# A change to a kernel

A Trainium2 kernel in Tile. Each change is traced through the code before it is run; then its result is given, and at the end why.

## The inputs

From the reference program:

~~~python
D_MODEL = 1024
BATCH = 1
SEQ = 256
DEPTH = 2
N_MIXERS = 3
D_PLE = 256
NORM_EPS = 1e-6
Q_BLOCK = 128
NEG_INF = -1e30
MLA_HEADS = 16
MLA_Q_RANK = 384
MLA_KV_RANK = 256
MLA_NOPE = 64
MLA_ROPE = 32
MLA_V = 64
ROPE_THETA = 10000.0
DIL_PATTERNS = ((128, 1), (512, 4), (2048, 16))
DIL_GROUPS = len(DIL_PATTERNS)
DIL_HEADS = 16
DIL_HEAD_DIM = 64
REL_BUCKETS = 32
REL_MAX_DIST = 2048
FOX_HEADS = 16
FOX_HEAD_DIM = 64
D_FF = -(-8 * D_MODEL // (3 * 256)) * 256
kernel_name = 'hybrid_mla_dilated_fox_trunk'
_drawn_inputs = setup_inputs
def setup_inputs(seed: int = 0) -> dict:
    key = jax.random.key(seed)
    ks = jax.random.split(key, 20)
    f32 = jnp.float32
    n_a, n_b, n_c = (len(range(m, DEPTH, N_MIXERS)) for m in range(N_MIXERS))
    def dense(k, shape):
        return jax.random.normal(k, shape, f32) * shape[-2] ** -0.5
    def gain(k, shape):
        return 1.0 + 0.1 * jax.random.normal(k, shape, f32)
    x = jax.random.normal(ks[0], (BATCH, SEQ, D_MODEL), f32)
    p = jax.random.normal(ks[1], (DEPTH, BATCH, SEQ, D_PLE), f32)
    offsets = jax.random.randint(ks[2], (BATCH, 1), 0, 4096, jnp.int32)
    positions = (offsets + jnp.arange(SEQ, dtype=jnp.int32)[None, :]).astype(jnp.int32)
    norm_g = gain(ks[3], (DEPTH, 4, D_MODEL))
    ffn_w_in = dense(ks[4], (DEPTH, D_MODEL, 2 * D_FF))
    ffn_w_out = dense(ks[5], (DEPTH, D_FF, D_MODEL))
    ple_w_proj = dense(ks[6], (DEPTH, D_PLE, D_MODEL))
    ple_w_gate = dense(ks[7], (DEPTH, D_MODEL, D_MODEL))
    rel_bias = 0.5 * jax.random.normal(ks[8], (REL_BUCKETS, DIL_GROUPS * DIL_HEADS), f32)
    mla_w_a = dense(ks[9], (n_a, D_MODEL, MLA_Q_RANK + MLA_KV_RANK + MLA_ROPE))
    mla_q_norm = gain(ks[10], (n_a, MLA_Q_RANK))
    mla_kv_norm = gain(ks[11], (n_a, MLA_KV_RANK))
    mla_w_uq = dense(ks[12], (n_a, MLA_Q_RANK, MLA_HEADS * (MLA_NOPE + MLA_ROPE)))
    mla_w_ukv = dense(ks[13], (n_a, MLA_KV_RANK, MLA_HEADS * (MLA_NOPE + MLA_V)))
    mla_w_o = dense(ks[14], (n_a, MLA_HEADS * MLA_V, D_MODEL))
    dil_w_qkv = dense(ks[15], (n_b, D_MODEL, DIL_GROUPS * 3 * DIL_HEADS * DIL_HEAD_DIM))
    dil_w_o = dense(ks[16], (n_b, DIL_HEADS * DIL_HEAD_DIM, D_MODEL))
    fox_w_qkvf = dense(ks[17], (n_c, D_MODEL, 3 * FOX_HEADS * FOX_HEAD_DIM + FOX_HEADS))
    fox_b_f = jax.random.uniform(ks[18], (n_c, FOX_HEADS), f32, 1.0, 5.0)
    fox_w_o = dense(ks[19], (n_c, FOX_HEADS * FOX_HEAD_DIM, D_MODEL))
    return {'x': x, 'p': p, 'positions': positions, 'norm_g': norm_g,
            'ffn_w_in': ffn_w_in, 'ffn_w_out': ffn_w_out,
            'ple_w_proj': ple_w_proj, 'ple_w_gate': ple_w_gate, 'rel_bias': rel_bias,
            'mla_w_a': mla_w_a, 'mla_q_norm': mla_q_norm, 'mla_kv_norm': mla_kv_norm,
            'mla_w_uq': mla_w_uq, 'mla_w_ukv': mla_w_ukv, 'mla_w_o': mla_w_o,
            'dil_w_qkv': dil_w_qkv, 'dil_w_o': dil_w_o,
            'fox_w_qkvf': fox_w_qkvf, 'fox_b_f': fox_b_f, 'fox_w_o': fox_w_o}
def setup_inputs(seed=0):
    import zlib
    import numpy as np
    out = dict(_drawn_inputs(seed))
    spreads = {}
    factors = {}
    for name, (base, spread) in spreads.items():
        noise = np.random.default_rng([zlib.crc32(name.encode()), seed]).standard_normal(out[name].shape)
        drawn = base * np.exp(spread * noise) if base else spread * noise
        out[name] = jnp.asarray(drawn.astype(out[name].dtype))
    for name, factor in factors.items():
        out[name] = (out[name] * factor).astype(out[name].dtype)
    return out
~~~

## The kernel

This version passes the check below. Parts that the changes do not touch are left out, as marked.

~~~python
import math
from contextlib import ExitStack
import numpy as np
import concourse.bass as bass
import concourse.tile as tile
from concourse import mybir
from concourse._compat import with_exitstack
F32 = mybir.dt.float32
F32R = mybir.dt.float32r
I32 = mybir.dt.int32
AF = mybir.ActivationFunctionType
ALU = mybir.AluOpType
T = 256
D = 1024
KT = 8
FF = 2816
NF = FF // 128
HEADS = 16
EPS = 1e-6
NEG = -1e30
NG = 3
DIL = (1, 4, 16)
SPAN = (128, 128, 128)
INV = [1.0, 0.5623413324356079, 0.3162277638912201, 0.17782793939113617, 0.10000000149011612,
       0.05623413249850273, 0.03162277489900589, 0.017782794311642647, 0.009999999776482582,
       0.005623413249850273, 0.003162277629598975, 0.0017782794311642647, 0.0010000000474974513,
       0.000562341301701963, 0.0003162277571391314, 0.00017782794020604342]
MLA_SCALE = 96 ** -0.5
DIL_SCALE = 64 ** -0.5
C_ID = 0
# ... lines 31 to 42 stand in the diff
def weight_plan(a):
    def tiles(w):
        k, n = w.shape
        return w.reshape(k // 128, 128, n).transpose(1, 0, 2)
# ... lines 47 to 50 left out
    out = []
    def square(tag, w):
        t = tiles(w)
        for c in range(4):
            out.append((tag + "_ko", flat(t[:, 2 * c:2 * c + 2, :512])))
        for o in range(4, 8):
            out.append((tag + "_ki", flat(t[:, :, o * 128:(o + 1) * 128])))
    def ple(i, o0):
        out.append(("proj", flat(tiles(a["ple_w_proj"][i])[:, :, o0 * 128:(o0 + 4) * 128])))
    def ffn(i):
        win = tiles(a["ffn_w_in"][i])
# ... lines 62 to 64 left out
        first = np.concatenate([*gu(0), *gu(1)], axis=2)
# ... lines 66 to 79 left out
    first = np.concatenate([wa[:, :, 384:640], rope, rope, rope, rope], axis=2)
# ... lines 81 to 104 left out
    for j in range(HEADS // 2):
        if j == 0:
            first = np.concatenate([qk(0, 0, 0), qk(0, 1, 0), qk(1, 0, 0), qk(1, 1, 0)], axis=2)
# ... lines 108 to 116 left out
    ple(1, 0)
    ffn(1)
    return out
def plan_units(widths):
# ... lines 121 to 138 stand in the diff
        for u, (i, n, w, off) in enumerate(self.units):
            c = 0
            for k in range(n):
                self.unit_of[i + k] = (u, c)
                c += widths[i + k]
        self.raw = {}
        self.loaded = 0
# ... lines 146 to 152 stand in the diff
            return
        u = self.loaded
        i, n, w, off = self.units[u]
        t = self.pool.tile([128, 2048], F32, tag="raw", bufs=self.NRAW, name=f"raw{u}")
        src = bass.AP(tensor=self.dram.tensor, offset=self.dram.offset + off, ap=[[w, 128], [1, w]])
        self.nc.sync.dma_start(t[:, :w], src)
        self.raw[u] = t
        self.loaded += 1
    def prep(self):
        i = self.prepped
        u, c = self.unit_of[i]
        while self.loaded <= u:
            self.load()
        w = self.widths[i]
# ... lines 167 to 178 stand in the diff
            self.prep()
    def next(self, tag, ahead=None, keep=False):
        i = self.cur
        assert self.tags[i] == tag, (i, self.tags[i], tag)
        if not keep:
            self.live = i
        self.top_up(self.ahead if ahead is None else ahead)
        self.cur += 1
        return self.tiles.pop(i)
class Bank:
    def __init__(self, t):
        self.t = t
        self.fresh = True
    def first(self):
# ... lines 193 to 205 stand in the diff
        return f"{s}_{uid[0]}"
    def sb(tag, shape, dt=F32, bufs=1, pool=None):
        return (pool or main).tile(shape, dt, tag=tag, bufs=bufs, name=nm(tag))
# ... lines 209 to 232 stand in the diff
    flip = cst[:, C_J:C_J + 128]
# ... lines 234 to 252 stand in the diff
            self.acc = sb("acc", [128, T], bufs=2)
        def add(self, src, eng):
            if self.n == 0:
                A.activation(self.acc, src, AF.Square)
            else:
                s = sb("sq", [128, T], bufs=3)
                A.activation(s, src, AF.Square)
                if self.n == 1:
                    V.scalar_tensor_tensor(self.acc, self.acc, D * EPS / 128, s, op0=ALU.add, op1=ALU.add)
                else:
                    eng.tensor_tensor(self.acc, self.acc, s, op=ALU.add)
            self.n += 1
    def colsum(b, acc, c0=0):
        for t in range(2):
            mm(b, b.t[:, c0 + t:c0 + t + 1], acc[:, t * 128:(t + 1) * 128], ones)
    def powcol(src, tag="rcol"):
        r = sb(tag, [128, 2], bufs=2)
        V.tensor_copy(r, src)
        G.tensor_tensor(r, r, mhalf, op=ALU.pow)
        return r
    def bcast(b, r, idm, c0=256):
# ... lines 274 to 313 stand in the diff
            for o in range(2):
                for k in range(2):
                    c = k * 512 + (2 * q + o) * 128
                    mm3(b, b.t[:, o * T:(o + 1) * T], ch[0][:, c:c + 128], ch[1][:, c:c + 128],
# ... lines 318 to 335 stand in the diff
            ch = ws.next("wa_ko", ahead=3)
        for o in range(3):
# ... lines 338 to 360 stand in the diff
            A.activation(x_[0][:, tl + k], src, AF.Copy, scale=cst[:, gcol + k:gcol + k + 1])
            V.scalar_tensor_tensor(x_[1][:, tl + k], src, cst[:, gcol + k:gcol + k + 1],
                                   x_[0][:, tl + k].bitcast(F32), op0=ALU.mult, op1=ALU.subtract)
# ... lines 364 to 366 left out
            else:
                A.activation(s, src, AF.Square)
                V.tensor_add(acc_, acc_, s)
    ckv = (sb("ckvh", [128, 2, T], F32R, pool=mp), sb("ckvl", [128, 2, T], F32R, pool=mp))
    cq = (sb("cqh", [128, 3, T], F32R, pool=mp), sb("cql", [128, 3, T], F32R, pool=mp))
    acckv = sb("acckv", [128, T], pool=mp)
# ... lines 373 to 388 stand in the diff
    colsum(bs2, acckv)
    pw2 = sb("pw2", [128, 2])
    V.tensor_mul(pw2, pw, pw)
    def second(s2, n):
        v = sb("v2", [128, 2], bufs=2)
        V.scalar_tensor_tensor(v, s2, 1024.0 / n, pw2, op0=ALU.mult, op1=ALU.mult)
        V.tensor_scalar(v, v, EPS, None, op0=ALU.add)
        r = powcol(v, "r2")
        V.scalar_tensor_tensor(r, r, 32.0, pw, op0=ALU.mult, op1=ALU.mult)
        return r
    rkv = second(bs2.t[:, 0:2], 256)
# ... lines 400 to 423 stand in the diff
        for o in range(4):
            if o % 2 == 0:
                bu.append(bank())
            for k in range(2):
                w0 = k * 512 + o * 128
                mm3(bu[-1], bu[-1].t[:, (o % 2) * T:(o % 2 + 1) * T], ch[0][:, w0:w0 + 128],
                    ch[1][:, w0:w0 + 128], ckv[0][:, k], ckv[1][:, k])
            if o == 0 and c == 0:
                V.tensor_copy(rbkv, bcast(bs2, rkv, ident))
            if o == 1 and c == 0:
# ... lines 434 to 439 stand in the diff
                    hd = 8 * c + 4 * (o // 2) + s
                    V.tensor_mul(k96[0:64, hd:hd + 3:2, :], src,
                                 rbkv[s * 64:(s + 1) * 64, None, :].to_broadcast([64, 2, T]))
    vt = sb("yg", [128, KT, T]).rearrange("p a b -> p (a b)").rearrange("p (t n) -> p t n", t=2)
    for c in range(2):
        ch = ws.next("uv")
        for t in range(2):
            b = bank()
            for k in range(2):
                sl = slice(t * 128, (t + 1) * 128)
# ... lines 450 to 459 stand in the diff
        a2 = sb("u2", [128, T], pool=mp, bufs=2)
        V.tensor_mul(a1, qr, cos)
        V.tensor_mul(a2, b.t[:, T:], sin)
        for s in range(4):
            G.tensor_tensor(q96[64:96, 4 * c + s, :], a1[s * 32:(s + 1) * 32], a2[s * 32:(s + 1) * 32], op=ALU.add)
    for c in range(4):
        if c % 2 == 0:
            ch = ws.next("uqr")
# ... lines 468 to 474 left out
        if len(rots) > 1:
            pc, pqr, pb = rots.pop(0)
            mm(pb, pb.t[:, T:], rotm, pqr)
            rope_finish(pc, pqr, pb)
    uqc = [None]
    def uq_nope(j):
        if j % 2 == 0:
            uqc[0] = ws.next("uqn")
        ch = uqc[0]
        b = bank()
        for k in range(3):
# ... lines 486 to 514 stand in the diff
        p = mP.pop(hd)
        for c in range(3):
            PE.transpose(b.t[:, c * 128:(c + 1) * 128], p[:, c * 128:(c + 1) * 128], ident)
        pt = sb("mpt", [128, 384], bufs=2, pool=mp)
        A.activation(pt, b.t[:, :384], AF.Copy)
        mPT[hd] = pt
    ot = new_x()
    def m_av(hd):
# ... lines 523 to 526 left out
        pt = mPT.pop(hd)
# ... lines 528 to 535 left out
    for st_ in range(HEADS + 3):
        if st_ < HEADS:
            m_score(st_)
            if st_ % 2 == 0 and st_ // 2 + 1 < HEADS // 2:
                uq_nope(st_ // 2 + 1)
        if 0 <= st_ - 2 < HEADS:
# ... lines 542 to 554 stand in the diff
        proj = sb("proj", [128, KT, T], pool=fp)
        pf = sb("pf", [128, 2, T], pool=fp)
        nc.gpsimd.dma_start(pf, pT[i])
        px = (sb("ph", [128, 2, T], F32R, pool=fp), sb("pl", [128, 2, T], F32R, pool=fp))
# ... lines 559 to 568 stand in the diff
            if k % 2 == 0:
                ch = ws.next("w_in_ko")
            for f in range(2):
                for o in range(2):
                    c = (k % 2) * 512 + (2 * f + o) * 128
# ... lines 574 to 582 stand in the diff
                gb[f] = bank()
            c = ws.next("w_u" if o else "w_g")
            for k in range(KT):
                mm3(gb[f], gb[f].t[:, o * T:(o + 1) * T], c[0][:, k * 128:(k + 1) * 128],
                    c[1][:, k * 128:(k + 1) * 128], x[0][:, k], x[1][:, k])
        def act(f):
# ... lines 589 to 595 left out
            uh = sb("uh", [128, T], F32R, bufs=5, pool=fp)
            ul = sb("ul", [128, T], F32R, bufs=5, pool=fp)
            A.activation(uh, sg, AF.Copy)
# ... lines 599 to 606 stand in the diff
        half(2, 1)
        V.tensor_copy(rbs, bcast(bst, r, ident32))
        for f in range(3):
            act(f)
        for f in range(3, NF):
            half(f, 0)
            half(f, 1)
            if f - 3 < NF - 4:
# ... lines 615 to 617 left out
                u.pop(f - 3)
            act(f)
        last = []
# ... lines 621 to 646 stand in the diff
        if k == 0:
            x1[0] = new_x()
            x1[1] = Acc()
# ... lines 650 to 674 stand in the diff
                                       ap=[[1, 128], [384, 6], [1, T]]))
        return t
    biases = {0: load_bias(0), 1: load_bias(1)}
    x, acc = x1
# ... lines 679 to 681 left out
    def qk_evac(j, g, b):
        V.tensor_mul(dQK[j][:, g, 0].rearrange("p (t i) -> p t i", t=2)[:, :, ::-1],
                     b.t[:, :T].rearrange("p (t i) -> p t i", t=2), rbd.rearrange("p (t i) -> p t i", t=2))
        V.tensor_mul(dQK[j][:, g, 1], b.t[:, T:], rbd)
# ... lines 686 to 702 left out
    def d_score(j, s):
        r = slice(s * 64, (s + 1) * 64)
        b0 = bank("A")
        b1 = psum.tile([128, 4, T], F32, tag="B2", bufs=1, name=nm("ds"))
        for g in range(NG):
            q, k = dQK[j][r, g, 0, :], dQK[j][r, g, 1, :]
            mm(b0, b0.t[:, g * 128:(g + 1) * 128], q[:, 0:128], k[:, 0:128])
            PE.matmul(b1[:, g, :], q[:, 128:256], k, start=g != 1, stop=True, skip_group_check=True)
        p = sb("dpr", [128, 1152], pool=dp, bufs=2)
# ... lines 712 to 718 stand in the diff
                               op0=ALU.add, op1=ALU.min, accum_out=st[:, 0:1])
        V.tensor_tensor_reduce(out=f1, in0=b1[:, 0:3, :].rearrange("p g k -> p (g k)"),
                               in1=bt[:, 3 * s:3 * s + 3, :].rearrange("p g k -> p (g k)"),
                               scale=-DIL_SCALE, scalar=3e38, op0=ALU.add, op1=ALU.min, accum_out=st[:, 1:2])
        A.activation(f0, f0, AF.Exp, bias=st[:, 0:1], scale=-1.0, accum_out=st[:, 2:3])
        A.activation(f1, f1, AF.Exp, bias=st[:, 1:2], scale=-1.0, accum_out=st[:, 3:4])
# ... lines 725 to 728 left out
        if s == 1 and j + 2 < HEADS // 2:
            biases[j + 2] = load_bias(j + 2)
    def d_trans(j, s):
        p = dP.pop((j, s))
        pt = sb("dpt", [128, NG, 384], pool=dp, bufs=2)
        for g in range(NG):
            b = bank()
            PE.transpose(b.t[:, 0:128], p[:, g * 128:(g + 1) * 128], flip)
            for c in range(2):
                PE.transpose(b.t[:, (c + 1) * 128:(c + 2) * 128],
                             p[:, 384 + g * T + c * 128:384 + g * T + (c + 1) * 128], flip)
            if g == 1:
                V.tensor_copy(pt[:, g], b.t[:, 0:384])
            else:
                A.activation(pt[:, g], b.t[:, 0:384], AF.Copy)
        dPT[j, s] = pt
    def d_av(j, s, ot):
        if s == 0:
            dO[j] = psum.tile([128, 512], F32, tag="C", bufs=1, name=nm("do"))
        o = dO[j][s * 64:(s + 1) * 64, :T]
        pt = dPT.pop((j, s))
        for g in range(NG):
            c = slice(g * 128 + s * 64, g * 128 + (s + 1) * 64)
            PE.matmul(o, dV[j][:, 0, c], pt[:, g, 0:256], start=g == 0, stop=False, skip_group_check=True)
            PE.matmul(o[:, 128:256], dV[j][:, 1, c], pt[:, g, 256:384], start=False, stop=g == NG - 1,
                      skip_group_check=True)
        if s:
            A.activation(ot[0][:, j], dO[j][:, :T], AF.Copy)
            V.tensor_sub(ot[1][:, j], dO[j][:, :T], ot[0][:, j].bitcast(F32))
# ... lines 758 to 773 stand in the diff
            for k in range(KT):
                if k % 2 == 0:
                    ch = ws.next("qk_ko")
# ... lines 777 to 784 left out
            qk_tile(b2_, 1)
            V.tensor_copy(rbd, bcast(bst, r, ident32))
            ot = new_x()
            for g, b in enumerate((b0, b1, b2_)):
                qk_evac(0, g, b)
        else:
            for g in range(NG):
# ... lines 792 to 830 stand in the diff
    large = 16 + (np.log(n / 16) / math.log(2048 / 16) * 16).astype(np.int64)
    return np.where(dist < 16, dist, np.minimum(large, 31))
def shape_constants():
    c = np.zeros((128, C_G), np.float32)
    p = np.arange(128)
    c[:, C_ID:C_ID + 128] = np.eye(128)
    c[:, C_ID32:C_ID32 + 128] = 32.0 * np.eye(128)
    m = np.arange(128)
    low = m % 32 < 16
    c[(m + 16)[low], C_ROT + m[low]] = -1.0
    c[(m - 16)[~low], C_ROT + m[~low]] = 1.0
    c[:, C_MASK + 128:C_MASK + 256] = np.where(p[None, :] <= p[:, None], 0.0, NEG)
    c[:, C_INV] = np.asarray(INV, np.float32)[p % 16]
    c[:, C_HPI] = math.pi / 2
# ... lines 845 to 859 stand in the diff
    a = {k: np.asarray(v) for k, v in inputs.items()}
    plan = weight_plan(a)
    tags = [t for t, _ in plan]
    widths = [w.shape[1] for _, w in plan]
    units, total = plan_units(widths)
    wts = np.empty(total, np.float32)
    for i, n, w, off in units:
        v = wts[off:off + 128 * w].reshape(128, w)
        c = 0
# ... lines 869 to 887 stand in the diff
           for n, v in arrays.items()]
    out = nc.dram_tensor("out_0", (D, T), F32, kind="ExternalOutput").ap()
    with tile.TileContext(nc) as tc:
# ... lines 891 to 893 left out
~~~

## The check

Each version is built for the chip and then run in the instruction-level simulator with its race detector on. The run must end, and the outputs must be finite and agree with the reference within bounds. A version can fail by a data race, a semaphore race, a deadlock, NaN or inf, wrong values, a read of memory that it has not written, or a refusal by the build. The simulator fills memory that was never written with NaN and refuses most reads of bytes that still belong to an earlier tile. Tile gives a tile its slot at its first write; tiles of one tag take their slots in the order in which the code first writes them, while other ready work may be reordered; a deadlock over slots is found when the kernel is built.

## Change 1, to the kernel above

~~~diff
--- before.py
+++ after.py
@@ -31,12 +31,12 @@
 C_ID32 = 128
 C_ROT = 256
 C_MASK = 384
-C_INV = 640
-C_HPI = 641
-C_ONE = 642
-C_MH = 643
-C_J = 645
-C_G = C_J + 128
+C_J = 640
+C_INV = C_J + 128
+C_HPI = C_INV + 1
+C_ONE = C_HPI + 1
+C_MH = C_ONE + 1
+C_G = C_MH + 2
 C_QN = C_G + 64
 C_KVN = C_QN + 3
 C_N = C_KVN + 2
@@ -121,18 +121,23 @@
     units, i, off = [], 0, 0
     while i < len(widths):
         n, w = 1, widths[i]
-        while i + n < len(widths) and w + widths[i + n] <= 2048:
+        while i >= 4 and i + n < len(widths) and w + widths[i + n] <= 2048:
             w += widths[i + n]
             n += 1
         units.append((i, n, w, off))
         off += 128 * w
         i += n
     return units, off
+def order(tc, later, earlier):
+    tc.add_manual_dep(later.ins, earlier.ins.name,
+                      mybir.DependencyInfo(mybir.DependencyClass.NoSync, mybir.DependencyReason.DATA),
+                      reason="order")
 class Stream:
     NRAW = 3
     NHL = 7
-    def __init__(self, nc, pool, dram, tags, widths):
-        self.nc, self.pool, self.dram = nc, pool, dram
+    def __init__(self, tc, pool, dram, tags, widths):
+        self.tc, self.nc, self.pool, self.dram = tc, tc.nc, pool, dram
+        self.behind = {}
         self.tags, self.widths = tags, widths
         self.units, _ = plan_units(widths)
         self.unit_of = {}
@@ -146,7 +151,7 @@
         self.prepped = 0
         self.cur = 0
         self.live = 0
-        self.ahead = 5
+        self.ahead = 1
         self.tiles = {}
     def load(self):
         if self.loaded == len(self.units):
@@ -167,12 +172,19 @@
         src = self.raw[u][:, c:c + w]
         h = self.pool.tile([128, 1024], F32R, tag="wh", bufs=self.NHL, name=f"wh{i}")
         l = self.pool.tile([128, 1024], F32R, tag="wl", bufs=self.NHL, name=f"wl{i}")
-        self.nc.scalar.activation(h[:, :w], src, AF.Copy)
-        self.nc.vector.tensor_sub(l[:, :w], src, h[:, :w].bitcast(F32))
+        a = self.nc.scalar.activation(h[:, :w], src, AF.Copy)
+        v = self.nc.vector.tensor_sub(l[:, :w], src, h[:, :w].bitcast(F32))
+        if i in self.behind:
+            ea, ev = self.behind.pop(i)
+            order(self.tc, a, ea)
+            order(self.tc, v, ev)
         self.tiles[i] = (h, l)
         self.prepped += 1
         if i + 1 < len(self.widths) and self.unit_of[i + 1][0] != u:
             self.load()
+    def hold(self, i, act, vec):
+        assert i >= self.prepped, (i, self.prepped)
+        self.behind[i] = (act, vec)
     def top_up(self, ahead):
         n = len(self.widths)
         while self.prepped < min(n, self.live + self.NHL, self.cur + 1 + ahead):
@@ -193,13 +205,12 @@
         f, self.fresh = self.fresh, False
         return f
 @with_exitstack
-def trunk(ctx: ExitStack, tc: tile.TileContext, tags, widths, wts, xT, pT, positions, consts,
-          rel, onehot, rmask, out):
+def trunk(ctx: ExitStack, tc: tile.TileContext, tags, widths, wts, xT, x2, pT, positions, consts,
+          rel, onehot, out):
     nc = tc.nc
     main = ctx.enter_context(tc.tile_pool(name="main", bufs=1))
     psum = ctx.enter_context(tc.tile_pool(name="psum", bufs=1, space=bass.MemoryType.PSUM))
     dpool = ctx.enter_context(tc.tile_pool(name="dscr", bufs=1, space=bass.MemoryType.DRAM))
-    ctx.enter_context(tc.manual_schedule())
     uid = [0]
     def nm(s):
         uid[0] += 1
@@ -209,24 +220,70 @@
     def bank(tag="in"):
         return Bank(psum.tile([128, 512], F32, tag=tag, bufs=4 if tag == "in" else 1, name=nm("ps" + tag)))
     V, A, G, PE = nc.vector, nc.scalar, nc.gpsimd, nc.tensor
-    ws = Stream(nc, main, wts, tags, widths)
+    ws = Stream(tc, main, wts, tags, widths)
     def mm(b, o, lhsT, rhs, stop=True):
         PE.matmul(o, lhsT, rhs, start=b.first(), stop=stop, skip_group_check=True)
     def mm3(b, o, wh, wl, xh, xl):
         mm(b, o, wh, xh, False)
         mm(b, o, wh, xl, False)
         mm(b, o, wl, xh, True)
+    mla = ExitStack()
+    mp = mla.enter_context(tc.tile_pool(name="mla", bufs=1))
     cst = sb("cst", [128, C_N])
     h = sb("h", [128, KT, T])
-    nc.scalar.dma_start(cst, consts)
-    for c in range(4):
-        nc.scalar.dma_start(h[:, 2 * c:2 * c + 2, :],
-                            bass.AP(tensor=xT.tensor, offset=xT.offset + c * 2 * T, ap=[[KT * T, 128], [1, 2 * T]]))
+    dma = nc.sync.dma_start
+    def load_x(k, n):
+        dma(h[:, k:k + n, :], bass.AP(tensor=xT.tensor, offset=xT.offset + k * T, ap=[[KT * T, 128], [1, n * T]]))
+    def gain(i, n, k):
+        c = C_G + (i * 4 + n) * 8 + k
+        return cst[:, c:c + 1]
+    def new_x():
+        return sb("xh", [128, KT, T], F32R, bufs=2), sb("xl", [128, KT, T], F32R, bufs=2)
+    def split(k, x, g):
+        if g is None:
+            a = A.activation(x[0][:, k], h[:, k], AF.Copy)
+            v = V.tensor_sub(x[1][:, k], h[:, k], x[0][:, k].bitcast(F32))
+        else:
+            a = A.activation(x[0][:, k], h[:, k], AF.Copy, scale=g)
+            v = V.scalar_tensor_tensor(x[1][:, k], h[:, k], g, x[0][:, k].bitcast(F32),
+                                       op0=ALU.mult, op1=ALU.subtract)
+        return a, v
+    posi = sb("posi", [128, T], I32, pool=mp)
+    dma(cst[:, C_INV:], consts[:, C_INV:])
+    dma(posi, bass.AP(tensor=positions.tensor, offset=positions.offset, ap=[[0, 128], [1, T]]))
+    load_x(0, 2)
     ws.load()
-    mla = ExitStack()
-    mp = mla.enter_context(tc.tile_pool(name="mla", bufs=1))
-    posi = sb("posi", [128, T], I32, pool=mp)
-    nc.gpsimd.dma_start(posi, bass.AP(tensor=positions.tensor, offset=positions.offset, ap=[[0, 128], [1, T]]))
+    load_x(2, 2)
+    ws.load()
+    load_x(4, 4)
+    ws.load()
+    oh = sb("q96", [128, HEADS * T], pool=mp)
+    rl = sb("rl", [33, NG * HEADS], pool=mp)
+    xt = sb("yg", [128, KT, T]).rearrange("p a b -> p (a b)").rearrange("p (t n) -> p t n", t=2)
+    nc.gpsimd.memset(rl[32:33, :], 1.0)
+    cos = sb("cos", [128, T], pool=mp)
+    sin = sb("sin", [128, T], pool=mp)
+    ang = sb("ang", [128, T], pool=mp)
+    kf = sb("kf", [128, T], pool=mp)
+    V.tensor_copy(ang, posi)
+    V.tensor_scalar(ang, ang, cst[:, C_INV:C_INV + 1], None, op0=ALU.mult)
+    V.tensor_scalar(kf, ang, 1.0 / (2 * math.pi), 12582912.0, op0=ALU.mult, op1=ALU.add)
+    V.tensor_scalar(kf, kf, -12582912.0, None, op0=ALU.add)
+    V.scalar_tensor_tensor(ang, kf, -6.25, ang, op0=ALU.mult, op1=ALU.add)
+    V.scalar_tensor_tensor(ang, kf, -17.0 / 512, ang, op0=ALU.mult, op1=ALU.add)
+    V.scalar_tensor_tensor(ang, kf, -(2 * math.pi - 6.25 - 17.0 / 512), ang, op0=ALU.mult, op1=ALU.add)
+    V.scalar_tensor_tensor(kf, ang, -1.0, ang, op0=ALU.mult, op1=ALU.max)
+    A.activation(sin, ang, AF.Sin, scale=0.5)
+    A.activation(cos, kf, AF.Sin, scale=-0.5, bias=cst[:, C_HPI:C_HPI + 1])
+    x = new_x()
+    for k in range(KT):
+        split(k, x, gain(0, 0, k))
+        if k in (1, 3):
+            ws.prep()
+    dma(cst[:, :C_INV], consts[:, :C_INV])
+    dma(xt, x2)
+    dma(oh[0:33, 0:NG * 384], onehot)
+    dma(rl[0:32, :], rel)
     ident = cst[:, C_ID:C_ID + 128]
     ident32 = cst[:, C_ID32:C_ID32 + 128]
     rotm = cst[:, C_ROT:C_ROT + 128]
@@ -234,19 +291,8 @@
     mask = cst[:, C_MASK:C_MASK + T]
     ones = cst[:, C_ONE:C_ONE + 1]
     mhalf = cst[:, C_MH:C_MH + 2]
-    def gain(i, n, k):
-        c = C_G + (i * 4 + n) * 8 + k
-        return cst[:, c:c + 1]
-    def new_x():
-        return sb("xh", [128, KT, T], F32R, bufs=2), sb("xl", [128, KT, T], F32R, bufs=2)
-    def split(k, x, g):
-        if g is None:
-            A.activation(x[0][:, k], h[:, k], AF.Copy)
-            V.tensor_sub(x[1][:, k], h[:, k], x[0][:, k].bitcast(F32))
-        else:
-            A.activation(x[0][:, k], h[:, k], AF.Copy, scale=g)
-            V.scalar_tensor_tensor(x[1][:, k], h[:, k], g, x[0][:, k].bitcast(F32),
-                                   op0=ALU.mult, op1=ALU.subtract)
+    def table(func, src):
+        A.activation(sb("tbl", [128, 1], bufs=2), src, func)
     class Acc:
         def __init__(self):
             self.n = 0
@@ -274,40 +320,39 @@
         for t in range(2):
             mm(b, b.t[:, c0 + t * 128:c0 + (t + 1) * 128], r[:, t:t + 1].to_broadcast([128, 128]), idm)
         return b.t[:, c0:c0 + 256]
-    yg = None
     px = None
-    def square_matmul(tag, x, evac, ko_done=0, ko_banks=None, chunk=None):
-        bs = ko_banks or [bank(), bank()]
-        for k in range(ko_done, KT):
+    def square_matmul(tag, x, dst, evac, inner):
+        for k in range(KT):
             if k % 2 == 0:
                 chunk = ws.next(tag + "_ko")
             for o in range(4):
                 c = (k % 2) * 512 + o * 128
-                mm3(bs[o // 2], bs[o // 2].t[:, (o % 2) * T:(o % 2 + 1) * T],
-                    chunk[0][:, c:c + 128], chunk[1][:, c:c + 128], x[0][:, k], x[1][:, k])
+                b, d = dst(o)
+                mm3(b, d, chunk[0][:, c:c + 128], chunk[1][:, c:c + 128], x[0][:, k], x[1][:, k])
         for o in range(4):
-            evac(o, bs[o // 2].t[:, (o % 2) * T:(o % 2 + 1) * T])
-        for o in range(4, KT):
-            b = bank()
+            evac(o, dst(o)[1])
+        for o in inner:
+            b, d = dst(o)
             ch = ws.next(tag + "_ki")
             for k in range(KT):
-                mm3(b, b.t[:, :T], ch[0][:, k * 128:(k + 1) * 128], ch[1][:, k * 128:(k + 1) * 128],
-                    x[0][:, k], x[1][:, k])
-            evac(o, b.t[:, :T])
-    def post_norm(i, n, acc, proj, o0, x, g_next, sq_next):
+                mm3(b, d, ch[0][:, k * 128:(k + 1) * 128], ch[1][:, k * 128:(k + 1) * 128], x[0][:, k], x[1][:, k])
+            evac(o, d)
+    def post_norm(i, n, acc, dst, proj, o0, x, g_next, sq_next, freed):
+        ch = ws.next("proj", ahead=0)
         b = bank()
         colsum(b, acc.acc)
         r = powcol(b.t[:, 0:2])
-        ple(i, proj, o0)
         rb = bcast(b, r, ident32)
         for k in range(KT):
-            V.tensor_mul(yg[:, k], yg[:, k], rb)
-            V.tensor_add(h[:, k], h[:, k], yg[:, k])
-            split(k, x, g_next(k))
-            if sq_next is not None:
+            y = sb("y", [128, T], bufs=3)
+            V.scalar_tensor_tensor(y, dst(k)[1], gain(i, n, k), rb, op0=ALU.mult, op1=ALU.mult)
+            V.tensor_add(h[:, k], h[:, k], y)
+            a, v = split(k, x, g_next(k))
+            if k % 2 and k // 2 < len(freed):
+                ws.hold(freed[k // 2], a, v)
+        if sq_next is not None:
+            for k in range(KT):
                 sq_next.add(h[:, k], G)
-    def ple(i, proj, o0):
-        ch = ws.next("proj", ahead=1)
         ph, pl = px
         for q in range(2):
             b = bank()
@@ -318,18 +363,16 @@
                         ph[:, k], pl[:, k])
             A.activation(proj[:, o0 + 2 * q:o0 + 2 * q + 2],
                          b.t.rearrange("p (o t) -> p o t", o=2), AF.Copy)
+    def wide_banks(first):
+        two = psum.tile([128, 2, 512], F32, tag="B2", bufs=1, name=nm("wide"))
+        a, c = bank("A"), bank("C")
+        bs = [a, c, Bank(two[:, 0, :]), Bank(two[:, 1, :])]
+        if first == "B":
+            bs = bs[2:] + bs[:2]
+        return lambda o: (bs[o // 2], bs[o // 2].t[:, (o % 2) * T:(o % 2 + 1) * T])
     def deferred_stat(b, acc):
         colsum(b, acc.acc)
         return powcol(b.t[:, 0:2], "rdef")
-    x = new_x()
-    acc = Acc()
-    for k in range(KT):
-        split(k, x, gain(0, 0, k))
-        if k == 1:
-            ws.top_up(1)
-    for k in range(KT):
-        acc.add(h[:, k], G)
-    ws.top_up(3)
     bkv, brp, bq, bst = bank(), bank(), bank(), bank("A")
     for k in range(KT):
         if k % 2 == 0:
@@ -338,23 +381,6 @@
             c = (k % 2) * 384 + o * 128
             b, d = (bkv, bkv.t[:, o * T:(o + 1) * T]) if o < 2 else (brp, brp.t[:, :T])
             mm3(b, d, ch[0][:, c:c + 128], ch[1][:, c:c + 128], x[0][:, k], x[1][:, k])
-    cos = sb("cos", [128, T], pool=mp)
-    sin = sb("sin", [128, T], pool=mp)
-    ang = sb("ang", [128, T], pool=mp)
-    kf = sb("kf", [128, T], pool=mp)
-    V.tensor_copy(ang, posi)
-    V.tensor_scalar(ang, ang, cst[:, C_INV:C_INV + 1], None, op0=ALU.mult)
-    V.tensor_scalar(kf, ang, 1.0 / (2 * math.pi), 12582912.0, op0=ALU.mult, op1=ALU.add)
-    V.tensor_scalar(kf, kf, -12582912.0, None, op0=ALU.add)
-    V.scalar_tensor_tensor(ang, kf, -6.25, ang, op0=ALU.mult, op1=ALU.add)
-    V.scalar_tensor_tensor(ang, kf, -17.0 / 512, ang, op0=ALU.mult, op1=ALU.add)
-    V.scalar_tensor_tensor(ang, kf, -(2 * math.pi - 6.25 - 17.0 / 512), ang, op0=ALU.mult, op1=ALU.add)
-    V.scalar_tensor_tensor(kf, ang, -1.0, ang, op0=ALU.mult, op1=ALU.max)
-    A.activation(sin, ang, AF.Sin, scale=0.5)
-    A.activation(cos, kf, AF.Sin, scale=-0.5, bias=cst[:, C_HPI:C_HPI + 1])
-    V.scalar_tensor_tensor(kf, sin, -2.0, sin, op0=ALU.mult, op1=ALU.mult)
-    V.scalar_tensor_tensor(sin, sin, 2.0, cos, op0=ALU.mult, op1=ALU.mult)
-    V.tensor_scalar(cos, kf, 1.0, None, op0=ALU.add)
     def low_rank(b, tl, n, x_, gcol, acc_):
         for k in range(n):
             src = b(k)
@@ -373,16 +399,24 @@
     accq = sb("accq", [128, T], pool=mp)
     krw = sb("krw", [128, T], pool=mp)
     low_rank(lambda k: bkv.t[:, k * T:(k + 1) * T], 0, 2, ckv, C_KVN, acckv)
-    A.activation(krw, brp.t[:, :T], AF.Copy)
+    pw = sb("pw", [128, 2], pool=mp)
+    for t in range(2):
+        A.activation(xt[:, t], xt[:, t], AF.Square, accum_out=pw[:, t:t + 1])
+    V.tensor_scalar(pw, pw, D * EPS, None, op0=ALU.add)
+    G.tensor_tensor(pw, pw, mhalf, op=ALU.pow)
+    V.scalar_tensor_tensor(kf, sin, -2.0, sin, op0=ALU.mult, op1=ALU.mult)
+    V.scalar_tensor_tensor(sin, sin, 2.0, cos, op0=ALU.mult, op1=ALU.mult)
+    V.tensor_scalar(cos, kf, 1.0, None, op0=ALU.add)
+    table(AF.Exp, cos[:, 0:1])
     def q_tile(o, b, d):
         c = ws.next("wa_q")
         for k in range(KT):
             mm3(b, d, c[0][:, k * 128:(k + 1) * 128], c[1][:, k * 128:(k + 1) * 128], x[0][:, k], x[1][:, k])
     q_tile(0, bq, bq.t[:, :T])
-    pw = deferred_stat(bst, acc)
     q_tile(1, bq, bq.t[:, T:])
     low_rank(lambda k: bq.t[:, k * T:(k + 1) * T], 0, 2, cq, C_QN, accq)
     rbp = bcast(bst, pw, ident32)
+    V.tensor_mul(krw, brp.t[:, :T], rbp)
     krot = bank("C")
     mm(krot, krot.t[:, :T], rotm, krw)
     bs2 = bank()
@@ -400,24 +434,23 @@
     bq2 = bank()
     q_tile(2, bq2, bq2.t[:, :T])
     low_rank(lambda k: bq2.t[:, :T], 2, 1, cq, C_QN + 2, accq)
-    q96 = sb("q96", [96, HEADS, T], pool=mp)
-    k96 = sb("k96", [96, HEADS, T], pool=mp)
+    tb = sb("xh", [128, KT, T], bufs=2).rearrange("p a b -> p (a b)")
+    scr = dpool.tile([HEADS, NG * 384], F32, name="scr")
+    for g in range(NG):
+        b = bank("C")
+        mm(b, b.t[0:HEADS, 0:384], rl[:, g * HEADS:(g + 1) * HEADS], oh[0:33, g * 384:(g + 1) * 384])
+        A.activation(tb[0:HEADS, g * 384:(g + 1) * 384], b.t[0:HEADS, 0:384], AF.Copy, scale=1.0 / DIL_SCALE)
+    nc.gpsimd.dma_start(scr, tb[0:HEADS, 0:NG * 384])
+    q96 = sb("q96", [128, HEADS * T], pool=mp).rearrange("p (h t) -> p h t", h=HEADS)[0:96]
+    k96 = sb("k96", [128, HEADS * T], pool=mp).rearrange("p (h t) -> p h t", h=HEADS)[0:96]
     u1 = sb("u1", [128, T], pool=mp, bufs=2)
     u2 = sb("u2", [128, T], pool=mp, bufs=2)
     R = slice(64, 96)
     V.tensor_mul(u1[R], krw[R], cos[R])
     V.tensor_mul(u2[R], krot.t[R, :T], sin[R])
-    V.tensor_add(u1[R], u1[R], u2[R])
-    V.tensor_mul(u1[R], u1[R], rbp[R])
-    for c in range(4):
-        d = k96[64:96, 4 * c:4 * c + 4, :]
-        s = u1[R][:, None, :].to_broadcast([32, 4, T])
-        if c % 2:
-            V.tensor_copy(d, s)
-        else:
-            A.activation(d, s, AF.Copy)
+    for c in range(HEADS):
+        G.tensor_tensor(k96[R, c, :], u1[R], u2[R], op=ALU.add)
     rbkv = sb("rbkv", [128, T], pool=mp)
-    rbq = sb("rbq", [128, T], pool=mp)
     bu = []
     for c in range(2):
         ch = ws.next("uk")
@@ -434,6 +467,10 @@
                 bs3 = bank("A")
                 colsum(bs3, accq)
                 rq = second(bs3.t[:, 0:2], 384)
+                rqs = sb("rqs", [128, 2], pool=mp)
+                rqn = sb("rqn", [128, 2], pool=mp)
+                V.tensor_scalar(rqs, rq, MLA_SCALE, None, op0=ALU.mult)
+                V.tensor_scalar(rqn, rq, -MLA_SCALE, None, op0=ALU.mult)
             if o % 2 == 1:
                 for s in range(2):
                     src = bu[-1].t[s * 64:(s + 1) * 64, :].rearrange("p (o t) -> p o t", o=2)
@@ -450,10 +487,6 @@
                 w0 = slice(k * 512, (k + 1) * 512)
                 mm3(b, b.t, ckv[0][:, k, sl], ckv[1][:, k, sl], ch[0][:, w0], ch[1][:, w0])
             A.activation(vt[:, t, c * 512:(c + 1) * 512], b.t, AF.Copy, scale=rkv[:, t:t + 1])
-            if c == 0 and t == 0:
-                V.tensor_copy(rbq, bcast(bs3, rq, ident))
-                V.tensor_mul(cos, cos, rbq)
-                V.tensor_mul(sin, sin, rbq)
     rots = []
     def rope_finish(c, qr, b):
         a1 = sb("u1", [128, T], pool=mp, bufs=2)
@@ -486,29 +519,34 @@
             w0 = k * 256 + (j % 2) * 128
             mm3(b, b.t[:, :T], ch[0][:, w0:w0 + 128], ch[1][:, w0:w0 + 128], cq[0][:, k], cq[1][:, k])
         for s in range(2):
-            V.tensor_mul(q96[0:64, 2 * j + s, :], b.t[s * 64:(s + 1) * 64, :T], rbq[s * 64:(s + 1) * 64, :])
+            A.activation(q96[0:64, 2 * j + s, :], b.t[s * 64:(s + 1) * 64, :T], AF.Copy)
     uq_nope(0)
     pc, pqr, pb = rots.pop(0)
     mm(pb, pb.t[:, T:], rotm, pqr)
     rope_finish(pc, pqr, pb)
-    def softmax(p, parts, scale):
-        st = sb("st", [128, 6], bufs=4)
+    def softmax(p, parts):
+        st = sb("st", [128, 8], bufs=4)
         for n, (c, s, a) in enumerate(parts):
-            V.tensor_tensor_reduce(out=p[:, c], in0=s, in1=a, scale=-scale, scalar=3e38,
+            V.tensor_tensor_reduce(out=p[:, c], in0=s, in1=a, scale=-1.0, scalar=3e38,
                                    op0=ALU.add, op1=ALU.min, accum_out=st[:, n:n + 1])
+        V.tensor_mul(st[:, 6:8], st[:, 0:2], rqs)
         for n, (c, s, a) in enumerate(parts):
-            A.activation(p[:, c], p[:, c], AF.Exp, bias=st[:, n:n + 1], scale=-1.0, accum_out=st[:, 2 + n:3 + n])
+            A.activation(p[:, c], p[:, c], AF.Exp, bias=st[:, 6 + n:7 + n], scale=rqn[:, n:n + 1],
+                         accum_out=st[:, 2 + n:3 + n])
         V.reciprocal(st[:, 4:6], st[:, 2:4])
         for n, (c, s, a) in enumerate(parts):
             V.tensor_scalar(p[:, c], p[:, c], st[:, 4 + n:5 + n], None, op0=ALU.mult)
+        return st
     mP, mPT, mO = {}, {}, {}
     def m_score(hd):
         b = bank("A" if hd % 2 == 0 else "C")
         mm(b, b.t[:, 0:128], q96[:, hd, 0:128], k96[:, hd, 0:128])
         mm(b, b.t[:, 128:384], q96[:, hd, 128:256], k96[:, hd, :])
         p = sb("mp", [128, 384], bufs=4, pool=mp)
-        softmax(p, [(slice(0, 128), b.t[:, 0:128], mask[:, 128:256]),
-                    (slice(128, 384), b.t[:, 128:384], mask)], MLA_SCALE)
+        st = softmax(p, [(slice(0, 128), b.t[:, 0:128], mask[:, 128:256]),
+                         (slice(128, 384), b.t[:, 128:384], mask)])
+        if hd == HEADS - 1:
+            table(AF.Sigmoid, st[:, 2:3])
         mP[hd] = p
     def m_trans(hd):
         b = bank()
@@ -542,13 +580,7 @@
             m_trans(st_ - 2)
         if 0 <= st_ - 3 < HEADS:
             m_av(st_ - 3)
-    yg = sb("yg", [128, KT, T])
-    def y_evac(i, n, acc_):
-        def evac(o, src):
-            acc_.add(src, V if o > 4 else G)
-            A.activation(yg[:, o], src, AF.Copy, scale=gain(i, n, o))
-        return evac
-    def sublayers(i, ot, ko_done, ko_banks, chunk, dst):
+    def sublayers(i, ot, first, done):
         nonlocal px
         ffn = ExitStack()
         fp = ffn.enter_context(tc.tile_pool(name=nm("ffn"), bufs=1))
@@ -559,10 +591,12 @@
         A.activation(px[0], pf, AF.Copy)
         V.tensor_sub(px[1], pf, px[0].bitcast(F32))
         a1 = Acc()
-        square_matmul("w_o", ot, y_evac(i, 1, a1), ko_done, ko_banks, chunk)
+        dst = wide_banks(first)
+        square_matmul("w_o", ot, dst, lambda o, src: a1.add(src, G if a1.n < 6 else V), (4, 6, 5, 7))
         x = new_x()
         a2 = Acc()
-        post_norm(i, 1, a1, proj, 0, x, lambda k: gain(i, 2, k), a2)
+        post_norm(i, 1, a1, dst, proj, 0, x, lambda k: gain(i, 2, k), a2,
+                  [ws.cur - 1 + ws.NHL])
         gb = {}
         gb[0], gb[1] = bank(), bank()
         for k in range(KT):
@@ -574,9 +608,7 @@
                     mm3(gb[f], gb[f].t[:, o * T:(o + 1) * T], ch[0][:, c:c + 128], ch[1][:, c:c + 128],
                         x[0][:, k], x[1][:, k])
         rbs = sb("rbs", [128, T])
-        accs = [bank("A"), None, None, bank("C")]
-        b2 = psum.tile([128, 2, 512], F32, tag="B2", bufs=1, name=nm("wacc"))
-        accs[1], accs[2] = Bank(b2[:, 0, :]), Bank(b2[:, 1, :])
+        dst = wide_banks("AC")
         u = {}
         def half(f, o):
             if o == 0:
@@ -599,8 +631,7 @@
             V.tensor_sub(ul, sg, uh.bitcast(F32))
             u[f] = (uh, ul)
         def down(f, c, o):
-            mm3(accs[o // 2], accs[o // 2].t[:, (o % 2) * T:(o % 2 + 1) * T], c[0][:, o * 128:(o + 1) * 128],
-                c[1][:, o * 128:(o + 1) * 128], *u[f])
+            mm3(*dst(o), c[0][:, o * 128:(o + 1) * 128], c[1][:, o * 128:(o + 1) * 128], *u[f])
         half(2, 0)
         bst = bank()
         r = deferred_stat(bst, a2)
@@ -621,26 +652,34 @@
         for n in range(4):
             last.append(ws.next("w_out", keep=n > 0))
         a3 = Acc()
-        ev = y_evac(i, 3, a3)
         def early(o):
             for n in range(3):
                 down(NF - 4 + n, last[n], o)
-        for o in range(3):
-            early(o)
-        for o in range(KT):
+        order = (0, 2, 4, 6, 1, 3, 5, 7)
+        for n in range(3):
+            early(order[n])
+        for n, o in enumerate(order):
             down(NF - 1, last[3], o)
-            ev(o, accs[o // 2].t[:, (o % 2) * T:(o % 2 + 1) * T])
-            if o + 3 < KT:
-                early(o + 3)
+            a3.add(dst(o)[1], G if n < 6 else V)
+            if n + 3 < KT:
+                early(order[n + 3])
         x = new_x()
-        post_norm(i, 3, a3, proj, 4, x, lambda k: None, None)
+        post_norm(i, 3, a3, dst, proj, 4, x, lambda k: None, None,
+                  [ws.cur - 4 + ws.NHL + n for n in range(4)])
         def gate_evac(o, src):
             sg = sb("sg", [128, T], bufs=2, pool=fp)
             A.activation(sg, src, AF.Sigmoid)
             V.tensor_mul(sg, sg, proj[:, o])
             V.tensor_add(h[:, o], h[:, o], sg)
-            dst(o)
-        square_matmul("gate", x, gate_evac)
+            done(o)
+        gb = {}
+        def gate_bank(o):
+            q = o // 2 if o < 4 else o
+            if q not in gb:
+                gb[q] = bank()
+            c = o % 2 if o < 4 else 0
+            return gb[q], gb[q].t[:, c * T:(c + 1) * T]
+        square_matmul("gate", x, gate_bank, gate_evac, (4, 5, 6, 7))
         ffn.close()
     x1 = [None, None]
     def to_next(k):
@@ -650,25 +689,9 @@
         split(k, x1[0], gain(1, 0, k))
         x1[1].add(h[:, k], V if k > 5 else G)
     mla.close()
-    sublayers(0, ot, 0, None, None, to_next)
+    sublayers(0, ot, "A", to_next)
     dil = ExitStack()
     dp = dil.enter_context(tc.tile_pool(name="dil", bufs=1))
-    oh = sb("bias", [128, 6, T], pool=dp, bufs=2)
-    rm = sb("bias", [128, 6, T], pool=dp, bufs=2)
-    rl = sb("rl", [32, NG * HEADS], pool=dp)
-    tb = sb("rtab", [HEADS, NG * 384], pool=dp)
-    ohf = oh.rearrange("p a b -> p (a b)")
-    rmf = rm.rearrange("p a b -> p (a b)")
-    nc.gpsimd.dma_start(ohf[0:32, 0:NG * 384], onehot)
-    nc.gpsimd.dma_start(rmf[0:HEADS, 0:NG * 384], rmask)
-    nc.gpsimd.dma_start(rl, rel)
-    scr = dpool.tile([HEADS, NG * 384], F32, name="scr")
-    for g in range(NG):
-        b = bank()
-        mm(b, b.t[0:HEADS, 0:384], rl[:, g * HEADS:(g + 1) * HEADS], ohf[0:32, g * 384:(g + 1) * 384])
-        V.scalar_tensor_tensor(tb[:, g * 384:(g + 1) * 384], b.t[0:HEADS, 0:384], 1.0 / DIL_SCALE,
-                               rmf[0:HEADS, g * 384:(g + 1) * 384], op0=ALU.mult, op1=ALU.add)
-    nc.gpsimd.dma_start(scr, tb)
     def load_bias(j):
         t = sb("bias", [128, 6, T], pool=dp, bufs=2)
         nc.gpsimd.dma_start(t, bass.AP(tensor=scr.tensor, offset=scr.offset + 2 * j * NG * 384,
@@ -712,7 +735,7 @@
         bt = biases[j]
         f0 = p[:, 0:384]
         f1 = p[:, 384:1152]
-        st = sb("st", [128, 6], bufs=4)
+        st = sb("st", [128, 8], bufs=4)
         V.tensor_tensor_reduce(out=f0.rearrange("p (g k) -> p g k", g=NG),
                                in0=b0.t[:, 0:384].rearrange("p (g k) -> p g k", g=NG),
                                in1=bt[:, 3 * s:3 * s + 3, 128:256], scale=-DIL_SCALE, scalar=3e38,
@@ -758,16 +781,6 @@
     ot = None
     for j in range(HEADS // 2):
         dQK[j] = sb("dqk", [128, NG, 2, T], pool=dp, bufs=2)
-        steps = []
-        if j:
-            steps = [lambda p=j - 1: d_score(p, 0), lambda p=j - 1: d_score(p, 1), None,
-                     lambda p=j - 1: d_trans(p, 0),
-                     lambda p=j - 1: (d_trans(p, 1), d_av(p, 0, ot)), lambda p=j - 1: d_av(p, 1, ot)]
-        def step():
-            if steps:
-                s_ = steps.pop(0)
-                if s_:
-                    s_()
         if j == 0:
             b0, b1, b2_, bst = bank(), bank(), bank("C"), bank("A")
             bb = [b0, b1]
@@ -792,39 +805,20 @@
                 b = bank()
                 for o in range(2):
                     qk_tile(b, o)
-                    if o == 1:
-                        qk_evac(j, g, b)
-                    step()
+                qk_evac(j, g, b)
         bs = [bank(), bank()]
         for n in range(4):
             v_chunk(j, n, bs)
-        while steps:
-            step()
-    jl = HEADS // 2 - 1
-    bs = [bank(), bank()]
-    def wo_part(k, ch):
-        for o in range(4):
-            c = (k % 2) * 512 + o * 128
-            mm3(bs[o // 2], bs[o // 2].t[:, (o % 2) * T:(o % 2 + 1) * T],
-                ch[0][:, c:c + 128], ch[1][:, c:c + 128], ot[0][:, k], ot[1][:, k])
-    d_score(jl, 0)
-    for c in range(3):
-        ch = ws.next("w_o_ko")
-        wo_part(2 * c, ch)
-        if c == 0:
-            d_score(jl, 1)
-        elif c == 1:
-            d_trans(jl, 0)
-        wo_part(2 * c + 1, ch)
-    d_trans(jl, 1)
-    ch = ws.next("w_o_ko")
-    wo_part(6, ch)
-    d_av(jl, 0, ot)
-    d_av(jl, 1, ot)
+        d_score(j, 0)
+        d_score(j, 1)
+        d_trans(j, 0)
+        d_trans(j, 1)
+        d_av(j, 0, ot)
+        d_av(j, 1, ot)
     dil.close()
     def store(k):
         nc.sync.dma_start(out[k * 128:(k + 1) * 128, :], h[:, k])
-    sublayers(1, ot, 7, bs, ch, store)
+    sublayers(1, ot, "B", store)
     assert ws.cur == len(widths)
 def t5_bucket(dist):
     n = np.maximum(dist.astype(np.float64), 1.0)
@@ -845,15 +839,15 @@
     c[:, C_J:C_J + 128] = np.eye(128)[::-1]
     c[:, C_ONE] = 1.0
     c[:, C_MH:C_MH + 2] = -0.5
-    onehot = np.zeros((32, NG, 384), np.float32)
-    rmask = np.full((HEADS, NG, 384), NEG / DIL_SCALE, np.float32)
+    onehot = np.zeros((33, NG, 384), np.float32)
+    onehot[32] = NEG
     rel = 255 - np.arange(384)
     for g, d in enumerate(DIL):
         ok = (rel >= 0) & (rel % d == 0) & (rel // d <= SPAN[g])
         b = t5_bucket(np.maximum(rel, 0))
         onehot[b[ok], g, np.nonzero(ok)[0]] = 1.0
-        rmask[:, g, ok] = 0.0
-    return c, onehot.reshape(32, -1), rmask.reshape(HEADS, -1)
+        onehot[32, g, ok] = 0.0
+    return c, onehot.reshape(33, -1)
 def kernel(**inputs):
     import concourse.bacc as bacc
     from concourse.bass_utils import run_bass_kernel_spmd
@@ -869,19 +863,19 @@
         for k in range(n):
             v[:, c:c + widths[i + k]] = plan[i + k][1]
             c += widths[i + k]
-    shp, onehot, rmask = shape_constants()
+    shp, onehot = shape_constants()
     consts = np.concatenate([
         shp, a["norm_g"].reshape(8, 8, 128).transpose(2, 0, 1).reshape(128, 64),
         a["mla_q_norm"][0].reshape(3, 128).T, a["mla_kv_norm"][0].reshape(2, 128).T], axis=1)
     arrays = {
         "wts": wts,
         "xT": np.ascontiguousarray(a["x"][0].T.reshape(KT, 128, T).transpose(1, 0, 2)).reshape(128, KT * T),
+        "x2": np.ascontiguousarray(a["x"][0].reshape(2, 128, D).transpose(1, 0, 2)),
         "pT": np.ascontiguousarray(a["p"][:, 0].transpose(0, 2, 1).reshape(2, 2, 128, T).transpose(0, 2, 1, 3)),
         "positions": np.ascontiguousarray(a["positions"].reshape(-1)),
         "consts": np.ascontiguousarray(consts),
         "rel": np.ascontiguousarray(a["rel_bias"]),
         "onehot": onehot,
-        "rmask": rmask,
     }
     nc = bacc.Bacc("TRN2", target_bir_lowering=False, num_devices=1)
     aps = [nc.dram_tensor("in_" + n, v.shape, mybir.dt.from_np(v.dtype), kind="ExternalInput").ap()
~~~

### Trace

1. Hunks in order.
- Constants: `C_J = 640`, `C_INV = C_J + 128` and the rest shift after it.
- `plan_units`: the first four tiles each get their own unit.
- `order`, `hold`, `behind`: NoSync edges on weight splits; `ahead` goes from 5 to 1.
- `manual_schedule()` is removed.
- Start: DMAs move to sync, `x2` lands in tag "yg", `oh` in tag "q96", `rl` becomes 33 rows, and sin/cos come early.
- `square_matmul` and `post_norm` keep sums in PSUM through `dst`; `wide_banks` takes tags A, C, B2.
- First norm: `pw` comes from `x2`; `krw` is scaled at evacuation.
- Bias table is built early into `tb` (tag "xh"); PSUM tag "C".
- `rbq` is removed; `rqs` and `rqn` enter `softmax`; `st` grows to 8 columns.
- `sublayers`: new bank order, `gate_bank`.
- Dilated loop is no longer interleaved; `rmask` is folded into `onehot`.

2. Constants. `C_J` spans 640 to 767, `C_INV` is 768, `C_HPI` 769, `C_ONE` 770, `C_MH` 771 and 772, `C_G` 773. The first DMA `cst[:, C_INV:]` carries the gains, `mhalf`, `C_HPI` and `ones`. The second carries the identities, `rotm`, `mask` and `flip`. The early readers are `gain(0, 0, k)`, `C_INV` and `C_HPI`, all in the first part.

3. Stream start. Three `ws.load()` calls fill the three raw slots with units 0, 1, 2. `prep()` at k = 1 splits tile 0 and then loads unit 3 into raw0's slot. That DMA waits for the Scalar and Vector reads of raw0, which need only raw0. At k = 3 the same happens with unit 4. Nothing in the splits waits on the later sync DMAs. There is no cycle.

4. `hold`. In the first `post_norm` call the list is `[ws.cur - 1 + ws.NHL]`, evaluated before `ws.next("proj")`. With cur = c, the previous `next` prepared to at most c+1, and `proj` with `ahead=0` asks for c+1. The held index is c+6, so `assert i >= self.prepped` holds. In the second call the indices are c+3 to c+6, attached at k = 1, 3, 5, 7; the plan has eight gate tiles after `proj`, so all exist. The local tuple named `order` inside `sublayers` does not hide the module function from `Stream.prep`. The edge is passed in the form from-instruction, to-name, which suits "later" waiting on "earlier".

5. Does tag "C" deadlock at the bias table? `krot` holds the single C slot, and its reader `V.tensor_mul(u2[R], krot.t[R, :T], sin[R])` is written after three `bank("C")` calls. The first of those waits for `krot`'s release. The reader needs only `krot`, `sin` and a fresh "u2" slot, none fed by the bias table. That ready Vector work may be placed first, so the slot frees. `q96` then waits for `oh`, which waits for the three matmuls; still no cycle.

6. Tag "xh": x, then `tb`, then `ot`, two slots. `ot` takes x's slot after `q_tile(2)`; the next `new_x()` takes `tb`'s after the DMA to `scr`. Tag "yg": `xt` is last read by the Square, then `vt` takes it. Row 32 of `rl` comes from the memset and rows 0 to 31 from the DMA, and `onehot` is 33 by 1152, so every operand byte has a writer. Masked entries give NEG times 1, scaled by 8, as before.

7. `pw`. `x2` is (128, 2, 1024) with token t·128+p at [p, t]. The Square sums along 1024, `D * EPS` is added, then power -0.5. The layout matches `colsum`. `rbp = bcast(bst, pw, ident32)` is now `bst`'s first use; its first matmul starts the bank and the second finds clear bits, so it overwrites.

8. The `krw` line: `V.tensor_mul(krw, brp.t[:, :T], rbp)`. Where do the inputs live? `brp` comes from `bank()`, a PSUM tile. `bcast` ends with `return b.t[:, c0:c0 + 256]`, and `b` is `bst = bank("A")`, also PSUM. Both tensor inputs are PSUM. The Trainium skill's PSUM page says a VectorE instruction may take at most one tensor input from PSUM, the second being read as zeros with no error from the chip. Neither exception (pointer scalars, match pairs) covers a `tensor_mul`. The old code copied `brp` to SBUF by Scalar and multiplied SBUF `u1` by `rbp`, one PSUM input.

9. Is that the only place? In `post_norm`, `V.scalar_tensor_tensor(y, dst(k)[1], gain(i, n, k), rb, ...)`: `dst(k)[1]` is a slice of A, C or B2, all PSUM, and `rb = bcast(b, r, ident32)` is a slice of a PSUM "in" bank. The gain is a pointer scalar in SBUF and does not count, yet the two tensors do. The removed line multiplied SBUF `yg` by `rb`. So the forbidden form appears once in MLA and eight times in each of four norm calls.

10. Consequence if the instruction were let through: `krw` is zero, so the rope part of every key is zero; `y` is zero, so `h` never takes the attention or FFN output. The results would be finite but far off.

11. Remaining places. `softmax`: p is -(s+mask), the exponent is p·rqn plus min·rqs, that is rq·MLA_SCALE·(s − max); column n of `rqs` matches query half n. `Acc.add` reads PSUM only by Scalar, and G adds SBUF tiles. The G adds into `k96[R, c]` read SBUF `u1`, `u2`. PSUM totals four "in", A, C and two for B2: eight banks.

12. Bank sharing in `wide_banks`: outputs 4 and 5 share B2[0], and 4 is read by Scalar before 5 is written in order (4, 6, 5, 7). Tile serializes the same-bank pair; 5's first matmul has no start and overwrites clear bits. `gate_bank` keys 0, 1, 4 to 7 are distinct.

13. Weighing. Slots, indices, layout and softmax algebra hold together. The two-PSUM-input Vector instructions of steps 8 and 9 are on every schedule. They break an operand rule, so a refusal of the instruction at build comes first; if the builder lets them by, the zeros give wrong values. The printed lines do not show the builder's check, so some doubt stays between these two, and a simulator that reads both inputs would let the version pass. The forecast is a refusal by the build.

Verdict before the run: the build refuses it (chance of passing: 30 in 100).

### Result

The version was refused by the build.

~~~text
AssertionError: tensor_tensor: in0 and in1 cannot both be in PSUM; an instruction reads at most one non-scalar input from PSUM (copy one to SBUF first)
  line 885, in kernel: trunk(tc, tags, widths, *aps, out)
  line 419, in trunk: V.tensor_mul(krw, brp.t[:, :T], rbp)
~~~

## Trying a fix

Step 8 found the fault that the message names: in line 419 `in0` is `brp.t[:, :T]` and `in1` is `rbp`. Step 9 found its twin in `post_norm`, which the build had not reached. Each place needs one operand in SBUF before the Vector instruction.

~~~diff
--- before.py
+++ after.py
@@ -343,5 +343,6 @@
         colsum(b, acc.acc)
         r = powcol(b.t[:, 0:2])
-        rb = bcast(b, r, ident32)
+        rb = sb("rbs", [128, T])
+        V.tensor_copy(rb, bcast(b, r, ident32))
         for k in range(KT):
             y = sb("y", [128, T], bufs=3)
@@ -417,5 +418,6 @@
     low_rank(lambda k: bq.t[:, k * T:(k + 1) * T], 0, 2, cq, C_QN, accq)
     rbp = bcast(bst, pw, ident32)
-    V.tensor_mul(krw, brp.t[:, :T], rbp)
+    A.activation(krw, brp.t[:, :T], AF.Copy)
+    V.tensor_mul(krw, krw, rbp)
     krot = bank("C")
     mm(krot, krot.t[:, :T], rotm, krw)
~~~

Each Vector instruction now reads one PSUM tensor, and the arithmetic is unchanged. Tag "rbs" exists already at this shape, so SBUF does not grow; its users follow one another in each sublayer, so its single slot should cause no deadlock. The remaining risk is a second fault that the refusal hid: the tag "C" wait of step 5, the SBUF total, or matmul order without `manual_schedule`. Chance of passing: 77 in 100.

The patched version gave wrong values.

~~~text
output 0 (1, 256, 1024): relative error 7.217e-01 (under 2e-2 is asked for); farthest at (0, 253, 724): -2.824267864227295 for 7.97822380065918
~~~

### A second try, on top of the first

The operand refusal is gone; a second fault it hid now shows. The message gives relative error 7.217e-01 against a bound of 2e-2, farthest at token 253, column 724, which is row 84 of output tile 5 (5 * 128 + 84). In `weight_plan`, `square` emits the "_ki" chunks for `o in range(4, 8)`. Change 1 makes the "w_o" call pass `(4, 6, 5, 7)`, and `square_matmul` takes one `ws.next(tag + "_ki")` per output. The second chunk, weight columns of tile 5, thus lands in output 6, and the third in output 5. Both tags are "w_o_ki", so `next` cannot object. "gate" still asks for `(4, 5, 6, 7)`. The plan must follow the consumer; reordering the plan for "w_o" keeps the change's alternation of banks, which restoring the call's order would lose.

~~~diff
--- before.py
+++ after.py
@@ -54,5 +54,5 @@
         for c in range(4):
             out.append((tag + "_ko", flat(t[:, 2 * c:2 * c + 2, :512])))
-        for o in range(4, 8):
+        for o in (4, 6, 5, 7) if tag == "w_o" else (4, 5, 6, 7):
             out.append((tag + "_ki", flat(t[:, :, o * 128:(o + 1) * 128])))
     def ple(i, o0):
~~~

Outputs 4, 6, 5, 7 now meet their own weight columns in both layers. Tags, widths and units stay the same, so stream timing, slots and the `hold` indices do not move, and "gate" keeps its order. The `down` order needs no such change, since it slices by `o`. The patch rests on every "w_o_ki" chunk coming from `square`, which is likely; a further numeric slip under this large error is the remaining risk. Chance of passing: 88 in 100.

The patched version passed the check.

The run confirms both repairs together: the build accepts the operands and the outputs agree, though the patched version was not run on a chip. That `square` emits the "w_o_ki" chunks was a guess at left-out call lines, which the pass bears out. Of the change, only the evacuation of `brp` directly by the multiply is taken back: the Scalar copy into `krw` returns, and the scaling by `rbp` still comes before `krot`. The tag "rbs" has one slot, so each of its tiles waits for the last read of the one before. The order (4, 6, 5, 7) is still written twice, in `square` and in the call.

## Why change 1 failed

The deciding rule for the refusal is that an instruction reads at most one non-scalar input from PSUM; the build states it, and the Trainium skill's PSUM page gives the same limit for VectorE. Before the change, `A.activation(krw, brp.t[:, :T], AF.Copy)` put `brp` into SBUF and `rbp` multiplied the SBUF tile `u1`; in `post_norm` the SBUF tile `yg` played that part. That the builder would refuse the `post_norm` line too was not run.

The wrong values have another rule: a weight stream carries no output index, so the order of consumption must equal the order of packing, and the tag assertion in `next` cannot tell two chunks of one tag apart. Before the change, `for o in range(4, KT)` in `square_matmul` matched `range(4, 8)` in `weight_plan`.

On a chip. The build refuses this version, so no program exists and nothing reaches a chip.

The trace in hindsight. The forecast was right, and by the real cause. Step 8 decided it. The result settles step 13's doubt whether the builder refuses or lets the instruction by. Step 9's second place, in `post_norm`, is real and was mended with it; step 10's finite but wrong results were never run for these operands.

Step 12 holds for the banks when `first` is "A" (with "B", `dst(4)` and `dst(5)` share tag A instead of B2[0]), but it passed over the weights, although it quotes the order (4, 6, 5, 7). Step 13's "Slots, indices, layout and softmax algebra hold together" is therefore false, as the first try's wrong values show. Its clause that a simulator that reads both inputs "would let the version pass" is false too: with the operands mended, the order of the weights still gave wrong values.

Step 5 leaned on scheduler freedom; the patched version keeps those lines, and its build found no deadlock.

To carry over. When a change keeps sums in PSUM instead of copying them out, trace both tensor inputs of each Vector instruction to their pools; when it reorders a loop that consumes a weight stream, compare that order with the packing loop.
